# A change to a kernel

A Trainium2 kernel in Tile. Each change is traced through the code before it is run; then its result is given, and at the end why.

## The inputs

From the reference program:

~~~python
D_MODEL = 1024
BATCH = 1
SEQ = 2048
DEPTH = 1
MIX_WIDTH = D_MODEL
SB_WIDTH = D_MODEL // 2
SB_HEADS = 8
SB_HEAD_DIM = SB_WIDTH // SB_HEADS
POOL_WIDTH = MIX_WIDTH - SB_WIDTH
POOL_WINDOWS = (2, 4, 8, 16)
POOL_GROUPS = len(POOL_WINDOWS)
POOL_GROUP_DIM = POOL_WIDTH // POOL_GROUPS
IN_WIDTH = 3 * SB_WIDTH + POOL_WIDTH
D_FF = -(-8 * D_MODEL // (3 * 256)) * 256
Q_BLOCK = 128
N_MOD = 6
EPS = 1e-6
kernel_name = "hybrid_stickbreak_pool_block"
_drawn_inputs = setup_inputs
def setup_inputs(seed: int = 0) -> dict:
    key = jax.random.key(seed)
    ks = jax.random.split(key, 16)
    f32 = jnp.float32
    def nrm(k, shape, fan_in):
        return jax.random.normal(k, shape, f32) * fan_in ** -0.5
    def gain(k):
        return 1.0 + 0.05 * jax.random.normal(k, (DEPTH, D_MODEL), f32)
    return {
        "x": jax.random.normal(ks[0], (BATCH, SEQ, D_MODEL), f32),
        "c": jax.random.normal(ks[1], (BATCH, D_MODEL), f32),
        "w_cond": nrm(ks[2], (DEPTH, D_MODEL, N_MOD * D_MODEL), D_MODEL),
        "b_cond": 0.01 * jax.random.normal(ks[3], (DEPTH, N_MOD * D_MODEL), f32),
        "g_mix_pre": gain(ks[4]),
        "g_mix_post": gain(ks[5]),
        "w_in": nrm(ks[6], (DEPTH, D_MODEL, IN_WIDTH), D_MODEL),
        "w_pool": nrm(ks[7], (DEPTH, POOL_GROUPS, POOL_GROUP_DIM, POOL_GROUP_DIM), POOL_GROUP_DIM),
        "pool_scale": 1.0 + 0.1 * jax.random.normal(ks[8], (DEPTH, POOL_WIDTH), f32),
        "w_out": nrm(ks[9], (DEPTH, MIX_WIDTH, D_MODEL), MIX_WIDTH),
        "g_ffn_pre": gain(ks[10]),
        "g_ffn_post": gain(ks[11]),
        "w_gate": nrm(ks[12], (DEPTH, D_MODEL, D_FF), D_MODEL),
        "w_up": nrm(ks[13], (DEPTH, D_MODEL, D_FF), D_MODEL),
        "w_down": nrm(ks[14], (DEPTH, D_FF, D_MODEL), D_FF),
    }
def setup_inputs(seed=0):
    import zlib
    import numpy as np
    out = dict(_drawn_inputs(seed))
    spreads = {}
    factors = {'b_cond': 3.724}
    for name, (base, spread) in spreads.items():
        noise = np.random.default_rng([zlib.crc32(name.encode()), seed]).standard_normal(out[name].shape)
        drawn = base * np.exp(spread * noise) if base else spread * noise
        out[name] = __import__('jax').numpy.asarray(drawn.astype(out[name].dtype))
    for name, factor in factors.items():
        out[name] = (out[name] * factor).astype(out[name].dtype)
    return out
~~~

## The kernel

This version passes the check below. Parts that the changes do not touch are left out, as marked.

~~~python
import itertools
from contextlib import ExitStack
import concourse.bass as bass
import concourse.tile as tile
from concourse import mybir
from concourse.masks import make_identity
from concourse._compat import with_exitstack
F32 = mybir.dt.float32
F32R = mybir.dt.float32r
AF = mybir.ActivationFunctionType
ALU = mybir.AluOpType
ET = mybir.EngineType
PSUM = bass.MemoryType.PSUM
DRAM = bass.MemoryType.DRAM
P = 128
S = 2048
D = 1024
KC = D // P
HK = KC // 2
HEADS = 8
DH = 64
SBW = 512
NG = 4
DFF = 2816
NF = DFF // P
TB = 512
NTB = S // TB
NT = S // P
EPS = 1e-6
NEG = -1e30
LAG = 2
OFF = 7
# ... lines 33 to 38 stand in the diff
@with_exitstack
def block_kernel(ctx, tc, x, c, w_cond, b_cond, g_mix_pre, g_mix_post, w_in, w_pool,
                 pool_scale, w_out, g_ffn_pre, g_ffn_post, w_gate, w_up, w_down, out):
    nc = tc.nc
    xf = x[0]
    of = out[0]
    w_cond, w_in, w_out = w_cond[0], w_in[0], w_out[0]
    w_gate, w_up, w_down = w_gate[0], w_up[0], w_down[0]
    w_pool = w_pool[0]
    def raw(ap):
        return ap.bitcast(F32)
    def split(hi, lo, src, low=nc.vector):
        nc.scalar.copy(hi, src)
        low.tensor_tensor(lo, src, raw(hi), ALU.subtract)
    def rows(w):
        return w.rearrange("(kc p) n -> p kc n", p=P)
    def mm3(ps, terms, first=True, last=True):
        n = len(terms)
        for i, ((lh, ll), (rh, rl)) in enumerate(terms):
            nc.tensor.matmul(ps, lh, rh, start=first and i == 0, stop=False)
            nc.tensor.matmul(ps, lh, rl, start=False, stop=False)
            nc.tensor.matmul(ps, ll, rh, start=False, stop=last and i == n - 1)
    def open_pool(stack, name, bufs=1, side=None):
# ... lines 62 to 72 left out
    x1d = [dt(f"x1d{i}", [P, D]) for i in range(NT)]
    h2d = [dt(f"h2d{i}", [P, KC, P]) for i in range(NT)]
    ga = [{n: dt(f"ga{sb}{n}", [P, NF // 2, TB]) for n in ("a11", "a12", "s1", "s2", "s3", "s4", "a22")} for sb in range(2)]
# ... lines 76 to 78 left out
    wod = [dt(f"wod{k}", [2, P, D]) for k in range(KC)]
    gmd = dt("gmd", [P, D])
    gfd = dt("gfd", [P, D])
# ... lines 82 to 85 left out
    mods = {n: const.tile([P, KC], F32, tag=n, name=n) for n in ("am", "bm", "af", "bf")}
# ... lines 87 to 89 left out
    def rstd_of(pool, ss, name):
        v = pool.tile([P, 1], F32, tag="rs_v", bufs=2, name=f"{name}_v")
        nc.vector.tensor_scalar(v, ss, 1.0 / D, EPS, ALU.mult, ALU.add)
# ... lines 93 to 95 left out
    def modulated_t(pool, new_ps, xs, a, b, name):
        for half in range(2):
# ... lines 98 to 101 left out
            h32 = ft("tr", f"{name}_h{half}", (P, 4, P)) if pool is fx else pool.tile([P, 4, P], F32, tag="h32", bufs=4, name=f"{name}_h{half}")
            for j in range(4):
                kc = 4 * half + j
                if half:
                    nc.scalar.activation(h32[:, j, :], pt[:, j * P:(j + 1) * P], AF.Identity,
                                         bias=b[:, kc:kc + 1], scale=a[:, kc:kc + 1])
                else:
                    nc.vector.tensor_scalar(h32[:, j, :], pt[:, j * P:(j + 1) * P],
                                            a[:, kc:kc + 1], b[:, kc:kc + 1], ALU.mult, ALU.add)
            yield slice(4 * half, 4 * half + 4), h32
# ... lines 112 to 118 left out
    def psum(tag, bufs, name):
        return psp.tile([P, TB], F32, tag=tag, bufs=bufs, name=name)
    turn = [0]
    def mm_ps(name, alone=False):
        turn[0] += 1
        return z_ps(name) if turn[0] % 2 and not alone else mm_only(name)
    def bank_cycle(*tags):
        tags = itertools.cycle(tags)
        return lambda name: psum(next(tags), 1, name)
    z_ps, t_ps, av_ps, mm_only = bank_cycle("z0", "z1", "z2"), bank_cycle("w0", "w1"), bank_cycle("a0", "a1"), bank_cycle("mm")
    ident_r = c1.tile([P, P], F32R, tag="ident_r", name="ident_r")
    nc.vector.tensor_copy(ident_r, ident)
    ones = c1.tile([P, P], F32, tag="ones", name="ones")
    nc.vector.memset(ones, 1.0)
    one = ones[:, 0:1]
    ones_r = c1.tile([P, P], F32R, tag="ones_r", name="ones_r")
    nc.vector.tensor_copy(ones_r, ones)
# ... lines 136 to 145 left out
    cs = c1.tile([P, KC], F32, tag="cs", name="cs")
# ... lines 147 to 155 left out
    cond = open_pool(condst, "cond", bufs=2, side="right")
    ht = {}
    lows = []
    c_sb = cond.tile([P, KC], F32, tag="c", bufs=1, name="c_sb")
    nc.sync.dma_start(c_sb, c[0].rearrange("(p kc) -> p kc", p=P))
    vrows = cond.tile([P, P], F32, tag="vrows", bufs=1, name="vrows")
# ... lines 162 to 165 left out
    nc.scalar.activation(cs, c_sb, AF.Sigmoid)
    nc.vector.tensor_tensor(cs, cs, c_sb, ALU.mult)
# ... lines 168 to 171 left out
    def cond_load(part, kc, wc):
        nc.sync.dma_start(wc, wc_rows[:, kc, part * D:(part + 1) * D])
        return wc
    def cond_step(acc, kc, wc):
        if kc == 0:
            nc.vector.tensor_scalar_mul(acc, wc, cs[:, 0:1])
        else:
            nc.vector.scalar_tensor_tensor(acc, wc, cs[:, kc:kc + 1], acc, ALU.mult, ALU.add)
    def new_wc(name):
        return cond.tile([P, D], F32, tag="wc", bufs=4, name=name)
    def new_acc(part):
        return cond.tile([P, D], F32, tag="acc", bufs=2, name=f"acc{part}")
    def column_part(acc, part, dst):
        ps = t_ps(f"cp{part}")
        for kc in range(KC):
            nc.tensor.matmul(ps[:, kc:kc + 1], acc[:, kc * P:(kc + 1) * P], ones[:, 0:1],
                             start=True, stop=True)
        nc.vector.tensor_tensor(dst, ps[:, 0:KC], colv[:, part * KC:(part + 1) * KC], ALU.add)
    def plus_one_times(dst, g0):
        nc.vector.scalar_tensor_tensor(dst, dst, 1.0, colv[:, g0:g0 + KC], ALU.add, ALU.mult)
    def gate_part(acc, part, g_post, dst):
        hi, lo = (tokp.tile([P, D], F32R, tag=tag, name=f"gs{part}{tag}") for tag in ("xt", "xs"))
        split(hi, lo, acc)
        g = spare[:, 2 + part // 5]
        nc.sync.dma_start(g, g_post.partition_broadcast(P))
        for _ in range(4):
            yield
        for half in range(2):
            cols = slice(half * TB, (half + 1) * TB)
            ps = z_ps(f"gp{part}_{half}")
            nc.tensor.matmul(ps, ones_r, hi[:, cols], start=True, stop=False)
            nc.tensor.matmul(ps, ones_r, lo[:, cols], start=False, stop=True)
# ... lines 204 to 215 stand in the diff
                nc.scalar.mul(wc, wc, cs[:, kc:kc + 1])
                other = wc if kc == 6 else other
                if kc == 7:
                    nc.gpsimd.tensor_tensor(wc, wc, other, ALU.add)
                    last_sum[part] = wc
            if kc == 0 and part in (2, 5):
                nc.vector.tensor_tensor(acc[0:1, :], acc[0:1, :], b, ALU.add)
            yield
    def cond_end(part, acc):
# ... lines 225 to 231 stand in the diff
        else:
            column_part(acc, part, mods["bf" if part == 3 else "af"])
            if part == 4:
                plus_one_times(mods["af"], 56)
    def rest_of_cond():
        end = iter(())
        for part in (2, 3, 4, 5):
            acc = new_acc(part)
            for _ in cond_sums(part, acc):
                next(end, None)
                yield
            for _ in end:
                pass
            end = cond_end(part, acc)
        for _ in end:
            yield
    def normed_rows(tb, j, xs=None):
        t0 = tb * TB + j * P
        xt = tokp.tile([P, D], F32, tag="xt", name=f"xt{tb}_{j}")
        ss = tokp.tile([P, 1], F32, tag="ss", name=f"ss{tb}_{j}")
        if xs is None:
            xs = tokp.tile([P, D], F32, tag="xs", name=f"xs{tb}_{j}")
# ... lines 254 to 259 left out
        if tb == 1:
            return lambda: nc.scalar.mul(xs, xt, r) if j % 2 else nc.vector.tensor_scalar_mul(xs, xt, r)
        nc.vector.tensor_scalar_mul(xs, xt, r)
        return xs
    def tokens(tb, k, cols=slice(0, TB)):
        if tb == 1:
            both = ht[1][k // HK]
            return both[:, 0, k % HK, cols], both[:, 1, k % HK, cols]
        return ht[tb][0][:, k, cols], ht[tb][1][:, k, cols]
    def new_tokens(tb):
        pool = {0: ha, 2: hb, 3: ha}[tb]
        ht[tb] = (pool.tile([P, KC, TB], F32R, tag="hi", name=f"hth{tb}"),
                  pool.tile([P, KC, TB], F32R, tag="lo", name=f"htl{tb}"))
    def put_tokens(tb, j, xs):
        hi, lo = ht[tb]
        cols = slice(j * P, (j + 1) * P)
        for kcs, h32 in modulated_t(tokp, t_ps, xs, mods["am"], mods["bm"], f"x{tb}_{j}"):
            eng = nc.gpsimd if kcs.start == 0 else nc.vector
            def low(h=hi[:, kcs, cols], l=lo[:, kcs, cols], src=h32, eng=eng):
                nc.scalar.copy(h, src)
                eng.tensor_tensor(l, src, raw(h), ALU.subtract)
            lows.append(low)
            if len(lows) > 1:
                lows.pop(0)()
            yield
        if j == 3:
            lows.pop(0)()
# ... lines 287 to 294 left out
    def store_qk(tb, ps, dst, name):
        pool, tag, bufs = (tokp, "e", 2) if tb < 2 else (wst, "e", 1)
        both = pool.tile([P, 2, TB], F32R, tag=tag, bufs=bufs, name=f"{name}_{tb}")
        split(both[:, 0], both[:, 1], ps)
        nc.sync.dma_start(dst[tb].rearrange("l p t -> p l t"), raw(both))
    def pool_ops(tb, ps, g):
# ... lines 301 to 305 left out
        def take():
            if m is None:
                nc.scalar.copy(u[:, 16:], ps)
            else:
                nc.scalar.mul(u[:, 16:], ps, 1.0 / win)
                nc.scalar.copy(m, ps)
            if tb == 2:
                nc.scalar.mul(u[:, 0:16], halo[g], 1.0 / win)
# ... lines 314 to 316 left out
        yield take
        prev, step, ahead, n = u, 1, 1, 0
        while step < win:
            cur = up.tile([P, 16 + TB], F32, tag=f"us{n % 2}", name=f"us{g}_{tb}_{step}")
            yield lambda: (nc.gpsimd if attending else nc.vector).tensor_tensor(cur[:, ahead:], prev[:, ahead:],
                                                  prev[:, ahead - step:16 + TB - step], ALU.add)
            prev, step, ahead, n = cur, 2 * step, ahead + 2 * step, n + 1
        if m is None:
            m = up.tile([P, TB], F32, tag="um", name=f"um{g}_{tb}")
        def mean():
            if tb > 1:
                nc.gpsimd.tensor_tensor(m, prev[:, 16:], m, ALU.subtract)
                nc.sync.dma_start(mtd[tb][4 + g], m)
                return
            nc.vector.scalar_tensor_tensor(m, prev[:, 16:], 1.0 / win, u[:, 16:], ALU.mult, ALU.subtract)
            if tb == 0:
                first = up.tile([P, 16], F32, tag="uf", name=f"uf{g}")
                nc.vector.tensor_tensor(first[:, 0:win], prev[:, 16:16 + win], rcnt[:, 0:win], ALU.mult)
                nc.vector.tensor_tensor(m[:, 0:win], first[:, 0:win], u[:, 16:16 + win], ALU.subtract)
# ... lines 336 to 339 left out
    def run_small():
        if urgent:
            urgent.pop(0)()
        elif small:
            op = next(small[0], None)
            if op is None:
                small.pop(0)
# ... lines 347 to 350 left out
    def chunk_load(chunk, th, pair=None):
        kind, m = chunk
        nm = f"w{kind}{m}_{th}"
        w32 = wst.tile([P, KC, P], F32, tag="w32", name=f"{nm}_32")
        n0 = base[kind] + m * P
        nc.sync.dma_start(w32, rows(w_in)[:, :, n0:n0 + P])
        return (w32, *(pair or (wsp.tile([P, KC, P], F32R, tag="wh", name=f"{nm}_h"),
                                wsp.tile([P, KC, P], F32R, tag="wl", name=f"{nm}_l"))))
    def chunk_split(c, part):
        ks = slice(2 * part, 2 * part + 2)
        split(c[1][:, ks, :], c[2][:, ks, :], c[0][:, ks, :], nc.gpsimd)
    def pieces(th, chunks, tasks, loaded):
        loaded = dict(enumerate(loaded))
        todo = {}
        for n in {n: 0 for n, _ in tasks if n not in loaded}:
            at = KC * [n for n, _ in tasks].index(n)
            todo.setdefault(at + LOAD_AT[th], []).append((n, None))
            for part in range(4):
                todo.setdefault(at + SPLIT_AT[th][part], []).append((n, part))
        for at in sorted(at for at in todo if at < 0):
            for n, part in todo[at]:
                loaded[n] = chunk_load(chunks[n], th)
        for i, (n, tb) in enumerate(tasks):
            kind, m = chunks[n]
            ps = mm_ps(f"{kind}{m}_{tb}", attending)
            for k in range(KC):
                if k == 0 and th and todo.get(KC * i, [(0, 0)])[0][1] is None:
                    loaded[todo[KC * i][0][0]] = chunk_load(chunks[todo[KC * i][0][0]], th)
                    todo[KC * i].pop(0)
                w = loaded[n]
                mm3(ps, [((w[1][:, k, :], w[2][:, k, :]), tokens(tb, k))],
                    first=k == 0, last=k == KC - 1)
                for c, part in todo.get(KC * i + k, ()):
                    if part is None:
                        loaded[c] = chunk_load(chunks[c], th)
                    else:
                        chunk_split(loaded[c], part)
# ... lines 388 to 393 left out
    def take_chunk(chunk, tb, ps):
        kind, m = chunk
        if kind == "u":
            ops = pool_ops(tb, ps, m)
            urgent.append(next(ops))
            small.append(ops)
        else:
            urgent.append(lambda: store_qk(tb, ps, (qd if kind == "q" else kd)[m], f"{kind}{m}"))
    def v_pieces(wvs, pool):
        for tb in (1, 0, 2, 3):
            for j in range(4):
                ps = mm_ps(f"v{tb}_{j}")
                cols = slice(j * P, (j + 1) * P)
                for k in range(KC):
                    mm3(ps, [(tokens(tb, k, cols), (wvs[0][:, k, :], wvs[1][:, k, :]))],
                        first=k == 0, last=k == KC - 1)
                    if k == KC - 1:
                        urgent.append(lambda a=(tb, j, ps, pool): store_v(*a))
                    run_small()
                    yield
    def store_v(tb, j, ps, pool):
        ve = tokp.tile([P, HEADS, 2, DH], F32R, tag="e", bufs=2, name=f"ve{tb}_{j}")
        split(ve[:, :, 0, :], ve[:, :, 1, :], ps.rearrange("p (h d) -> p h d", d=DH))
        nc.sync.dma_start(vd[tb][j * P:(j + 1) * P], raw(ve.rearrange("p h l d -> p h (l d)")))
    def drain_small():
        while small or urgent:
            run_small()
    def weave(main, sides):
        done = [0] * len(sides)
        for n, _ in enumerate(main):
            for i, (ops, first, every) in enumerate(sides):
                if n >= first + done[i] * every:
                    done[i] += 1
                    next(ops, None)
        for ops, _, _ in sides:
            for _ in ops:
                pass
    chunks = [("q", 0), ("k", 0), ("q", 1), ("u", 0), ("k", 1), ("u", 1), ("q", 2), ("u", 2), ("k", 2),
              ("u", 3), ("q", 3), ("k", 3)]
    early = [hb.tile([P, 4, D], F32, tag=tag, name=f"early_{tag}") for tag in ("hi", "lo")]
    for g in range(NG):
        nc.gpsimd.memset(halo[g], 0.0)
    new_tokens(0)
    turned = hc.tile([P, KC, TB], F32, tag="hi", name="turned")
    wcs = hc.tile([P, 4, 2, TB], F32, tag="lo", name="wcs")
    loaded = []
    def row_load(tb, j):
        t0 = tb * TB + j * P
        nc.sync.dma_start(early[tb][:, j, :], xf[t0:t0 + P, :])
        return early[tb][:, j, :]
    ready = [row_load(0, j) for j in range(4)]
# ... lines 445 to 453 stand in the diff
            pt = t_ps(f"x0_{j}_pt{half}")
            for k in range(4):
                nc.tensor.transpose(pt[:, k * P:(k + 1) * P], ready[j][:, (4 * half + k) * P:(4 * half + k + 1) * P], ident)
            dst = turned[:, 4 * half:4 * half + 4, j * P:(j + 1) * P]
            src = pt.rearrange("p (k t) -> p k t", t=P)
            if half:
                nc.scalar.copy(dst, src)
            else:
                nc.vector.tensor_copy(dst, src)
    def sums_load(half, pair):
        two = wcs[:, pair]
        nc.sync.dma_start(two, wc_rows[:, 2 * pair:2 * pair + 2, halves[half]])
        wc = cond.tile([P, 2, TB], F32, tag="wc", bufs=4, name=f"wc1_{half}_{pair}")
        nc.sync.dma_start(wc, wc_rows[:, 2 * pair:2 * pair + 2, D + half * TB:D + (half + 1) * TB])
        return two, wc
    def sums_step(half, pair, two, wc):
# ... lines 470 to 498 stand in the diff
        nc.vector.scalar_tensor_tensor(am, am, 1.0, colv[:, 48 + 4 * half:52 + 4 * half], ALU.add, ALU.mult)
    def modulate(tb, kc, src):
        hi, lo = tokens(tb, kc)
        a, b = mods["am"][:, kc:kc + 1], mods["bm"][:, kc:kc + 1]
# ... lines 503 to 509 stand in the diff
    def turn1(kc):
        pt = t_ps(f"x1_{kc}")
        for j in range(4):
            nc.tensor.transpose(pt[:, j * P:(j + 1) * P], early1[j][:, kc * P:(kc + 1) * P], ident)
        modulate(1, kc, pt)
    first_ps = {}
    first_banks = {(0, 0): mm_only, (0, 1): av_ps, (1, 1): av_ps}
    def first_products(n, tb, *ks):
# ... lines 518 to 525 stand in the diff
    for pair in range(4):
        turn_rows(pair)
        sums_step(0, pair, *coming[pair])
    loaded += [chunk_load(chunks[n], 0) for n in range(2)]
    early1 = [row_load(1, j) for j in range(4)]
    coming = [sums_load(1, pair) for pair in range(2)]
    loaded.append(chunk_load(chunks[2], 0, [tokp.tile([P, KC, P], F32R, tag="xs", name=f"third{n}") for n in "hl"]))
    coming += [sums_load(1, pair) for pair in range(2, 4)]
    ht[1] = [hb.tile([P, 2, HK, TB], F32R, tag="hi", name="ht1a")]
# ... lines 535 to 540 stand in the diff
    first_products(0, 0, 0, 1)
    scales = [normed_rows(1, 0, early1[0]), normed_rows(1, 1, early1[1])]
    chunk_split(loaded[1], 0)
    chunk_split(loaded[1], 1)
    modulate0(2, 3)
    scales += [normed_rows(1, 2, early1[2]), normed_rows(1, 3, early1[3])]
    first_products(1, 0, 0, 1)
    first_products(0, 0, 2, 3)
    chunk_split(loaded[1], 2)
    chunk_split(loaded[1], 3)
    for scale in scales:
# ... lines 552 to 561 stand in the diff
    turn1(3)
    first_products(2, 0, 2, 3)
    sums_step(1, 2, *coming[2])
    first_products(0, 1, 0, 1)
    first_products(1, 1, 0, 1)
    sums_step(1, 3, *coming[3])
    first_products(0, 1, 2, 3)
    sums_end(1)
    first_products(1, 1, 2, 3)
    modulate0(4, 5)
    chunk_split(loaded[2], 2)
    chunk_split(loaded[2], 3)
    modulate0(6, 7)
    first_products(2, 1, 0, 1, 2, 3)
    ht[1].append(hc.tile([P, 2, HK, TB], F32R, tag="lo", name="ht1b"))
    loaded.append(chunk_load(chunks[3], 0, [tokp.tile([P, KC, P], F32R, tag="xt", name=f"fourth{n}") for n in "hl"]))
    for ks in ((4, 5), (6, 7)):
        for n in range(3):
            first_products(n, 0, *ks)
            if n < 2:
                turn1(ks[n])
            run_small()
    spare = hc.tile([P, 4, D], F32, tag="hi", name="spare")
    rest = rest_of_cond()
    for n in range(3):
        for ks in ((4, 5), (6, 7)):
            first_products(n, 1, *ks)
            run_small()
            next(rest)
            if n < 2:
                chunk_split(loaded[3], 2 * n + ks[0] // 6)
# ... lines 593 to 598 stand in the diff
                    pool.tile([P, KC, SBW], F32R, tag="wvl", bufs=1, name="wvl")))
        for j in range(4):
            cols = slice(j * P, (j + 1) * P)
            w32 = spare[:, j].rearrange("p (k n) -> p k n", k=KC)
            nc.sync.dma_start(w32, rows(w_in)[:, :, 2 * SBW + j * P:2 * SBW + (j + 1) * P])
            yield
            for part in range(4):
                ks = slice(2 * part, 2 * part + 2)
# ... lines 607 to 613 stand in the diff
        p32 = spare[:, 0].rearrange("p (k n) -> p k n", k=KC)
        nc.sync.dma_start(p32[:, 0:NG], w_pool.rearrange("g p n -> p g n"))
        yield
        for g in range(NG):
            wp.append([pool.tile([P, P], F32R, tag=f"wp{n}{g}", bufs=1, name=f"wp{n}{g}") for n in "hl"])
            pt = t_ps(f"wpt{g}")
            nc.tensor.transpose(pt[:, 0:P], p32[:, g], ident)
            nc.vector.tensor_scalar_mul(p32[:, g], pt[:, 0:P], colv[:, 64 + g:65 + g])
            yield
            split(*wp[g], p32[:, g])
            yield
    def out_weight_ops():
        w32 = hc.tile([P, KC, TB], F32, tag="hi", name="wo32")
        parts = hc.tile([P, 2, 4, TB], F32R, tag="lo", name="wo_parts")
        jobs = [(k, half) for k in (4, 5, 6, 7, 0, 1, 2, 3) for half in range(2)]
# ... lines 629 to 631 left out
        def store(i):
            k, half = jobs[i]
            for l in range(2):
                nc.sync.dma_start(wod[k][l][:, half * TB:(half + 1) * TB], raw(parts[:, l, i % 4]))
        for i in range(4):
            load(i)
        for _ in range(4):
            yield
        pss = {}
        for i in range(len(jobs) + 1):
            if i < len(jobs):
                split(parts[:, 0, i % 4], parts[:, 1, i % 4], w32[:, i % KC], (nc.gpsimd, nc.vector)[i % 2])
# ... lines 644 to 648 left out
            if i in pss:
                split(parts[:, 0, (i - 2) % 4], parts[:, 1, (i - 2) % 4], pss[i])
                store(i - 2)
                yield
            if i and jobs[i - 1][0] >= 4:
                pss[i + 1] = av_ps(f"wf{i}")
                mm3(pss[i + 1], [(wp[jobs[i - 1][0] - 4], (parts[:, 0, (i - 1) % 4], parts[:, 1, (i - 1) % 4]))])
# ... lines 656 to 658 left out
    def first_filler_ops():
        for part in range(4):
            chunk_split(first_filler, part)
# ... lines 662 to 668 left out
    def block_loads(h, tb):
# ... lines 670 to 675 left out
        for l in range(2):
            half = slice(l * DH, (l + 1) * DH)
            nc.sync.dma_start(raw(qt[half]), qd[hp][tb][:, r, :].rearrange("l d t -> d l t"))
            nc.sync.dma_start(raw(kt[half]), kd[hp][tb][l, r, :])
        nc.sync.dma_start(raw(vt), vd[tb][:, h, :].rearrange("(b p) e -> p b e", p=P))
# ... lines 681 to 683 left out
    def weights_step(u, i):
        h, tb, sc = u
# ... lines 686 to 689 left out
        z = z_ps(f"z{nm}")
# ... lines 691 to 699 left out
        scans.append((u, i, pr, sg, L, nm))
    def scan_step(u, i, pr, sg, L, nm):
        diag = u[1] == u[2]
        carry = carries.pop(i, None)
# ... lines 704 to 714 left out
        wss.setdefault(u, []).append(w)
    def turn_step(u, b):
        h, tb, sc = u
# ... lines 718 to 725 left out
        split(wh[:, lo0:], wl[:, lo0:], wt[:, lo0:])
        return wh, wl, lo0
    def values_step(u, b, wh, wl, lo0):
        h, tb, sc = u
        hp, j = h // 2, h % 2
        first = sc == tb and b == 0
        last = sc == 0 and b == 3
        if first:
# ... lines 734 to 736 left out
        nc.tensor.matmul(av[:, lo0:], vb, wh[:, lo0:], start=first, stop=False)
        nc.tensor.matmul(av[:, lo0:], vb, wl[:, lo0:], start=False, stop=last)
        if last:
            end = (h, tb) == (HEADS - 1, NTB - 1)
            o1 = (up if end else wsp).tile([P, TB], F32, tag="um" if end else "o1", bufs=1, name=f"o1_{h}_{tb}")
            nc.scalar.copy(o1, av)
# ... lines 743 to 745 left out
        h, tb, sc = u
# ... lines 747 to 752 left out
    def fillers():
        yield from pieces(1, chunks, tasks, [first_filler])
        while small or urgent:
# ... lines 756 to 767 left out
    for _ in range(START):
# ... lines 769 to 771 left out
    idle = psum("z2", 1, "idle")
    nc.vector.memset(idle, 0.0)
    z_ps, t_ps, av_ps, mm_only = bank_cycle(*('z0', 'z1')), bank_cycle(*('w0', 'w1', 'a1')), bank_cycle(*('a0',)), bank_cycle(*('mm',))
# ... lines 775 to 783 left out
    def mix_load(T):
        tb, cols = T // 4, slice((T % 4) * P, (T % 4 + 1) * P)
# ... lines 786 to 799 left out
    def mix_split(T, m32):
        mh = wsp.tile([P, KC, P], F32R, tag="wh", name=f"mh_{T}")
        ml = wsp.tile([P, KC, P], F32R, tag="wl", name=f"ml_{T}")
        for half in range(2):
            ks = slice(4 * half, 4 * half + 4)
            split(mh[:, ks], ml[:, ks], m32[:, ks])
        return T, mh, ml
    def mix_products(T, mh, ml):
        pss = []
        for nh in range(2):
            cs2 = slice(nh * TB, (nh + 1) * TB)
            pss.append(f_ps(f"mix{T}_{nh}"))
            for k in range(KC):
                mm3(pss[nh], [((mh[:, k, :], ml[:, k, :]), (wo[k][0][:, cs2], wo[k][1][:, cs2]))],
                    first=k == 0, last=k == KC - 1)
# ... lines 815 to 829 left out
    for n in range(len(steps) + OFF):
        if len(waiting) > LAG:
            values_step(*waiting.pop(0))
# ... lines 833 to 840 left out
        if n >= OFF:
            u, b = steps[n - OFF]
            waiting.append((u, b, *turn_step(u, b)))
# ... lines 844 to 848 left out
        for pool, here in ((hb, not wo and taken >= HB_FREE), (ha, len(wo) == 4 and fill is None)):
            if here:
                hi, lo = (pool.tile([P, 4, D], F32R, tag=tag, name=f"wo_{pool.name}{tag}")
# ... lines 852 to 871 left out
    NTS = SBT // P
    HF = NF // 2
    used = [0]
    def operand(name):
        used[0] += 1
        pool = fx if fx is not None and used[0] % (RB + 1) == 0 else ring
        return [pool.tile([P, TB], F32R, tag=f"w{n}", bufs=1 if pool is fx else RB, name=f"{name}_{n}") for n in "hl"]
# ... lines 879 to 883 left out
    def put(ops, n, cols, src, low=nc.vector):
# ... lines 885 to 914 left out
    def put_h2(T, xs, pool=None):
        i, second = T % NTS % HK, T % NTS >= HK
        cols = slice(i * P, (i + 1) * P)
        for kcs, h32 in modulated_t(pool or op, f_ps, xs, mods["af"], mods["bf"], f"f{T}"):
# ... lines 919 to 938 left out
    class Step:
        def __init__(self, pairs, split, mm, take=()):
            self.pairs, self.split, self.mm, self.take, self.ahead = pairs, split, mm, list(take), []
    def quarters(w32):
        return [w32[:, i, k:k + HK, :].rearrange("p k n -> p (k n)") for i in (0, 1) for k in (0, HK)]
    def matrix(kind, src, sb, j, take):
# ... lines 945 to 953 left out
        def s3():
            st["s3"] = ft("sr", f"{name}_s3")
            nc.gpsimd.tensor_tensor(st["s3"], st["a11"], st["s1"], ALU.subtract)
        def s1():
            nc.gpsimd.tensor_tensor(st["s1"], st["s1"], st["a22"], ALU.add)
        def s2():
            st["s2"] = ft("sr", f"{name}_s2")
            nc.gpsimd.tensor_tensor(st["s2"], st["s1"], st["a11"], ALU.subtract)
        def s4():
            st["s4"] = ft("sr", f"{name}_s4")
            nc.gpsimd.tensor_tensor(st["s4"], st["a12"], st["s2"], ALU.subtract)
        def plus(tag, ps, rest):
            t = ft("tr" if turn_back else tag, f"{tag}{name}")
            nc.vector.tensor_tensor(t, ps, rest, ALU.add)
            return t
        def take_p1(ps):
            st["p1"] = ft("tr" if turn_back else "cu" if sb == j == 0 and kind == "u" else "p1", f"p1{name}")
            nc.scalar.copy(st["p1"], ps)
# ... lines 972 to 975 left out
        def take_p5(ps):
            take(1, 1, ps, st["u3"])
            st["u4"] = plus("u4", ps, st["u2"])
        def step(w, t, after):
            def split_w():
                h, l = operand(f"{name}_{w}")
                split(h, l, st[w])
                st[w + "r"] = [x.rearrange("p (k n) -> p k n", k=HK) for x in (h, l)]
            def mm():
                st["ps"] = ps = f_ps(f"{t}_{name}")
                (wh, wl), (th, tl) = st[w + "r"], ops[t]
                mm3(ps, [((wh[:, k, :], wl[:, k, :]), (th[:, k, :], tl[:, k, :])) for k in range(HK)])
                return ps
            s = Step(1, split_w, mm)
            s.take = [(1, lambda: after(s.ps))]
            return s
        r = [step("a11", "b11", take_p1),
             step("a12", "b21", lambda ps: take(0, 0, ps, st["p1"])),
# ... lines 994 to 996 left out
             step("a22", "t4", lambda ps: take(1, 0, ps, st["u3"])),
             step("s4", "b22", lambda ps: take(0, 1, ps, st["u4"]))]
        short = 3 if turn_back and kind == "g" else 5
        r[0].ahead = [(5 if short == 3 else 8, load), (short, s3), (short, s1),
                      (short - 1, s2), (-4 if sb == j == 0 else 1, s4)]
        return r
    def gate_up(sb, j):
        ss = {}
        def take_gate(i, tb, ps, rest):
            s = ss[i, tb] = ft("s", f"s{sb}_{j}_{i}{tb}")
            nc.vector.tensor_tensor(s, ps, rest, ALU.add)
            nc.scalar.activation(s, s, AF.Silu)
        def keep(n, s):
            nc.sync.dma_start(ga[sb][n][:, j, :], s)
        def take_up(i, tb, ps, rest):
            s = ss[i, tb]
            u = ft("cu", f"cu{sb}_{j}_{i}{tb}")
            nc.vector.tensor_tensor(u, ps, rest, ALU.add)
# ... lines 1015 to 1020 left out
            nc.gpsimd.tensor_tensor(s3, a11, s, ALU.subtract)
            keep("s3", s3)
            nc.gpsimd.tensor_tensor(s, s, a22, ALU.add)
            keep("s1", s)
            nc.gpsimd.tensor_tensor(s2, s, a11, ALU.subtract)
            keep("s2", s2)
            nc.gpsimd.tensor_tensor(s4, a12, s2, ALU.subtract)
# ... lines 1028 to 1030 left out
        if sb == 0 and j > 0:
            for i, at in [(j - 1, {HF - 2: 7, HF - 1: 1}.get(j, 10))] + [(j, 9)] * (j == HF - 1):
                for n, op in zip((8, 5, 4, 2, 0), down_sums(i)):
                    r[at].ahead.append((n, op))
        return r
    def combine(eng, b11, b12, b21, b22):
        for n, t, x, y, op in (("t3", b12, b22, b12, ALU.subtract), ("t2", b11, b12, b11, ALU.add),
                               ("t1", b22, b22, b11, ALU.subtract), ("t4", b21, b21, b11, ALU.subtract)):
            eng.tensor_tensor(t, x, y, op)
            yield n, t
    def down_sums(j):
        st = []
        def load():
            for i, n0 in ((j, 0), (j, TB), (j + HF, 0), (j + HF, TB)):
                st.append(ft("tr", f"wd{i}_{n0}"))
                nc.sync.dma_start(st[-1], w_down[i * P:(i + 1) * P, n0:n0 + TB])
            st.append(combine(nc.gpsimd, *st))
# ... lines 1048 to 1051 left out
    def raw_tokens(tags, sb, i):
        r = []
        for n, tag in enumerate(tags):
# ... lines 1055 to 1057 left out
            r.append(t)
        return r
    def late_operands():
        slots = ["tr"] * 4 + ["gs"] * 3 + ["u4"]
        todo = [(n, i) for n in LATE for i in range(HK)]
        raw = []
        def load():
            if len(raw) < len(todo):
                n, i = todo[len(raw)]
                t = ft(slots[len(raw) % len(slots)], f"{n}{i}_raw", (P, HK, P))
                nc.sync.dma_start(t, lated[n][i] if n in lated else h2d[HK + i][:, HK:KC, :])
                raw.append(t)
        for _ in slots:
            load()
        for m, (n, i) in enumerate(todo):
            put(ops, n, slice(i * P, (i + 1) * P), raw[m])
# ... lines 1074 to 1077 left out
        put_h2(*late.pop(0), fx)
        yield
    def token_operands():
        raw = raw_tokens(["sr"] * 4, 1, 0)
        yield
        for i in range(HK):
            cols = slice(i * P, (i + 1) * P)
            b11, b12, b21, b22 = raw
            for n, t in (("b11", b11), ("b21", b21), ("b22", b22)):
                put(ops, n, cols, t)
                yield
            for n, t in combine(nc.gpsimd, *raw):
                yield
                put(ops, n, cols, t)
            if i + 1 < HK:
                raw = raw_tokens(["sr"] * 4, 1, i + 1)
                yield
    def down(sb, dn):
# ... lines 1096 to 1099 left out
        def start():
            st["gf"] = gf = ft("gf", f"gf{sb}", (P, D))
            nc.sync.dma_start(gf, gfd)
            st["ss"] = dn().tile([P, NTS, 2], F32, tag="fss", bufs=1, name=f"fss{sb}")
            for n in ("v", "u"):
                st[n] = [ft(slots.pop(0), f"y{sb}_{n}{i}") for i in range(HK)]
        def add_block(ps, i, j, g, w):
            cols = slice(i * P, (i + 1) * P)
            mm3(ps, [((g[0][:, cols], g[1][:, cols]), w)], first=j == 0, last=j == HF - 1)
        def phase(n, a, b, parts, held=0):
            if b[0] == "b":
                src = wd_rows[b[1] == "2"][:, :, (b[2] == "2") * TB:][:, :, 0:TB]
            else:
                src = td[b]
            ph = {}
            QF = 3 if n == "p1" else 4
# ... lines 1116 to 1122 stand in the diff
                    nc.sync.dma_start(t[:, 0:m], ga[sb][a][:, j:j + m, :])
                def load_w():
                    ph["w", j] = t = ft("tr", f"w{name}")
                    nc.sync.dma_start(t, src[:, j, :])
# ... lines 1127 to 1136 stand in the diff
                def mm():
                    if j == 0:
                        ph["ps"] = [f_ps(f"dn{sb}{n}_{i}") for i in range(HK)]
                    for i in range(HK):
                        add_block(ph["ps"][i], i, j, *ph[j])
                s = Step(2, split_gw, mm)
                if j % QF == 0:
                    s.ahead.append((5, load_g))
                s.ahead.append((5, load_w))
# ... lines 1146 to 1156 stand in the diff
                        for j in range(HF - held, HF):
                            add_block(ph["ps"][i], i, j, *ph[j])
                    after = [(i, f) for f in parts[:2]] + ([(i - 1, parts[3])] if i else []) + [(i, parts[2])]
                    after += [(i, parts[3])] * (i == HK - 1)
                    return Step(0, lambda: None, mm, [(1, lambda i=i, f=f: f(i, ph["ps"][i])) for i, f in after])
                r += [tail(i) for i in range(HK)]
            return r
        def add(t, ps, rest):
            nc.vector.tensor_tensor(t, ps, rest, ALU.add)
        def half_done(t, row, half, junk, eng=nc.gpsimd):
            nc.scalar.activation(junk, t, AF.Square, accum_out=st["ss"][:, row, half:half + 1])
            eng.tensor_tensor(t, t, st["gf"][:, half * TB:(half + 1) * TB], ALU.mult)
        def row_tile(tag, kind, row):
            if not sb:
                return ft(tag, f"{kind}{sb}_{row}{tag}")
            return dn().tile([P, TB], F32, tag=f"{kind}{tag}", bufs=NTS, name=f"{kind}{sb}_{row}{tag}")
        def fetch(row):
            st["x1", row] = [row_tile(tag, "x1b", row) for tag in ("cu", "s")]
            for half, t in enumerate(st["x1", row]):
                nc.sync.dma_start(t, x1d[sb * NTS + row][:, half * TB:(half + 1) * TB])
            if not sb:
                st["c", row] = c = ft("gs", f"cr{row}")
                nc.sync.dma_start(c, f0d[row])
        def norm(row):
            r = st["ss"][:, row, 0:1]
            nc.vector.tensor_tensor(r, r, st["ss"][:, row, 1:2], ALU.add)
            nc.vector.tensor_scalar(r, r, 1.0 / D, EPS, ALU.mult, ALU.add)
            nc.gpsimd.tensor_tensor(r, r, mhalf, ALU.pow)
        def finish(row, c):
            r = st["ss"][:, row, 0:1]
            T = sb * NTS + row
            x1 = st["x1", row]
            for half in (1, 0):
                if half or sb and row == HK - 1:
                    nc.vector.scalar_tensor_tensor(c[half], c[half], r, x1[half], ALU.mult, ALU.add)
                else:
                    nc.scalar.mul(c[half], c[half], r)
                    nc.gpsimd.tensor_tensor(c[half], c[half], x1[half], ALU.add)
                nc.sync.dma_start(of[T * P:(T + 1) * P, half * TB:(half + 1) * TB], c[half])
        def first_half(row, ps, rest):
            c = st["c", row] = row_tile("gs", "c", row)
            add(c, ps, rest)
        def first_half_done(row, ps):
            c = st["c", row]
            half_done(c, row, int(row >= HK), ps)
            if not sb:
                nc.sync.dma_start(f0d[row], c)
        def p1(i, ps):
            nc.scalar.copy(st["u"][i], ps)
# ... lines 1206 to 1211 left out
        def p6(i, ps):
            add(st["u"][i], ps, st["u"][i])
        def p7(i, ps):
            add(st["v"][i], ps, st["u"][i])
# ... lines 1216 to 1222 left out
        def p4(i, ps):
            add(st["v"][i], ps, st["v"][i])
# ... lines 1225 to 1244 left out
        r[0].ahead.append((0, start))
# ... lines 1246 to 1248 left out
    def halves():
# ... lines 1250 to 1254 left out
        def last():
# ... lines 1256 to 1258 left out
        for sb in range(2):
            for j in range(HF):
                r += gate_up(sb, j)
            d = down(sb, lambda sb=sb: pools[sb])
            d[0].ahead.insert(0, (0, last if sb else switch))
# ... lines 1264 to 1268 left out
    ahead = {}
    for n, s in enumerate(steps):
        for k, do in s.ahead:
            ahead.setdefault(max(n - k, -1), []).append(do)
    split_to = 0
    def split_up_to(n):
        nonlocal split_to
        while split_to < len(steps) and sum(s.pairs for s in steps[n:split_to + 1]) <= PAIRS:
            steps[split_to].split()
            split_to += 1
    late = []
    def produce(T):
        nonlocal fx, split_to
        if T == SEQUENCE[-1]:
            ahead[-1].pop(0)()
            while split_to < 2:
                steps[split_to].split()
                split_to += 1
        if T not in mixed:
            for _ in mix_products(*mix_split(*mix_add(*mix_load(T)))):
                pass
# ... lines 1290 to 1292 left out
    for n, T in enumerate(SEQUENCE):
        late.append((T, after_mix(T)))
        if T != SEQUENCE[-1]:
            produce(SEQUENCE[n + 1])
        if len(late) > 1:
            put_h2(*late.pop(0))
# ... lines 1299 to 1305 left out
    for do in ahead.pop(-1):
        do()
    for n, s in enumerate(steps):
        for do in ahead.get(n, []):
            do()
        s.ps = s.mm()
        split_up_to(n)
        for do in takes.pop(n, []):
# ... lines 1314 to 1328 left out
def kernel(**inputs):
# ... lines 1330 to 1334 left out
    for name in _INS:
        a = _np.ascontiguousarray(inputs[name])
        arrays[f"in_{name}_dram"] = a
        args.append(nc.dram_tensor(f"in_{name}_dram", a.shape, mybir.dt.from_np(a.dtype), kind="ExternalInput").ap())
# ... lines 1339 to 1343 left out
~~~

## The check

Each version is built for the chip and then run in the instruction-level simulator with its race detector on. The run must end, and the outputs must be finite and agree with the reference within bounds. A version can fail by a data race, a semaphore race, a deadlock, NaN or inf, wrong values, a read of memory that it has not written, or a refusal by the build. The simulator fills memory that was never written with NaN and refuses most reads of bytes that still belong to an earlier tile. Tile gives a tile its slot at its first write; tiles of one tag take their slots in the order in which the code first writes them, while other ready work may be reordered; a deadlock over slots is found when the kernel is built. The race detector takes semaphore waits and drains, with what follows from them, as order. Queue order serves between TensorE's matmuls and transposes, except in the row-tile case below; on another engine it does not order a compute instruction's write after an earlier compute instruction's read, whatever the distance. It also counts as data races, when nothing orders them, two engines on one PSUM bank and 32-partition quadrant, reads included; two matmuls from different row tiles of one tiling mode into one bank and quadrant; and two Pool instructions in which different Q7 cores both read or both write the same 16 partitions, the cores being counted from each operand's start partition. A wait on an engine's compute instruction covers its earlier compute instructions. Most reads of SBUF or PSUM bytes last written under another tensor's name are refused, padding included.

## Change 1, to the kernel above

~~~diff
--- before.py
+++ after.py
@@ -33,6 +33,7 @@
 PRB = 6
 FT = {"sr": 4, "p1": 1, "u2": 2, "u3": 2, "u4": 1, "cu": 2, "s": 6, "gs": 3, "tr": 4, "gf": 1}
 PAIRS, HELD = 6, 4
+HELD_AT = (20, 12)
 RB = PAIRS - 1
 LOAD_AT = (-20, -8)
 SPLIT_AT = ((-14, -11, -8, -5), (-8, -6, -4, -2))
@@ -204,12 +205,16 @@
             nc.vector.tensor_tensor(g[:, cols], g[:, cols], ps, ALU.mult)
         nc.sync.dma_start(dst, g)
     last_sum = {}
+    ahead_wc, coming_wc = [(part, kc) for part in (2, 3, 4, 5) for kc in range(KC)], []
     def cond_sums(part, acc):
         if part in (2, 5):
             b = cond.tile([1, D], F32, tag="brow", bufs=1, name=f"br{part}")
             nc.sync.dma_start(b, b_cond[0:1, part * D:(part + 1) * D])
         for kc in range(KC):
-            wc = cond_load(part, kc, new_wc(f"wc{part}_{kc}") if kc < 6 else spare[:, kc - 6])
+            while ahead_wc and len(coming_wc) <= 4:
+                p, k = ahead_wc.pop(0)
+                coming_wc.append(cond_load(p, k, new_wc(f"wc{p}_{k}") if k < 6 else spare[:, k - 6]))
+            wc = coming_wc.pop(0)
             if kc < 6:
                 cond_step(acc, kc, wc)
             else:
@@ -225,7 +230,7 @@
         yield
         yield
         nc.vector.tensor_tensor(acc, acc, last_sum.pop(part), ALU.add)
-        for _ in range(1 if part in (2, 5) else 4):
+        for _ in range(1 if part in (2, 5) else 6):
             yield
         if part in (2, 5):
             yield from gate_part(acc, part, *((g_mix_post, gmd) if part == 2 else (g_ffn_post, gfd)))
@@ -445,9 +450,9 @@
     for j in range(4):
         normed_rows(0, j, ready[j])
     acc0 = new_acc(0)
-    sums = z_ps("am")
+    sums = [z_ps("am")]
     row = cond.tile([1, TB], F32, tag="brow", bufs=1, name="am_row")
-    acc1 = cond.tile([P, 2, TB], F32, tag="acc", bufs=2, name="acc1")
+    acc1 = cond.tile([P, D], F32, tag="acc", bufs=2, name="acc1")[:, 0:TB]
     halves = [slice(half * TB, (half + 1) * TB) for half in range(2)]
     def turn_rows(j):
         for half in range(2):
@@ -470,29 +475,21 @@
         for kk in range(2):
             kc = 2 * pair + kk
             cond_step(acc0[:, halves[half]], kc, two[:, kk])
-            if not half:
-                nc.tensor.matmul(sums[0:1, :], cs[:, kc:kc + 1], wc[:, kk], start=kc == 0, stop=kc == KC - 1)
-            elif not kk:
-                cond_step(acc1[:, 0], kc, wc[:, kk])
+            if not half or kk:
+                nc.tensor.matmul(sums[half][0:1, :], cs[:, kc:kc + 1], wc[:, kk], start=kc == half, stop=kc == KC - 1)
             else:
-                nc.scalar.mul(wc[:, kk] if pair else acc1[:, 1], wc[:, kk], cs[:, kc:kc + 1])
-                if pair:
-                    nc.gpsimd.tensor_tensor(acc1[:, 1], acc1[:, 1], wc[:, kk], ALU.add)
+                cond_step(acc1, kc, wc[:, kk])
     def sums_end(half):
         ks = slice(4 * half, 4 * half + 4)
-        if not half:
-            nc.scalar.copy(row, sums[0:1, :])
-        else:
-            nc.vector.tensor_tensor(acc1[:, 0], acc1[:, 0], acc1[:, 1], ALU.add)
+        nc.scalar.copy(row, sums[half][0:1, :])
         ps = t_ps(f"am_columns{half}")
         for kc in range(4 * half, 4 * half + 4):
             nc.tensor.matmul(ps[:, KC + kc:KC + kc + 1], acc0[:, kc * P:(kc + 1) * P], ones[:, 0:1], start=True, stop=True)
         for kc in range(4 * half, 4 * half + 4):
             cols = slice(kc % 4 * P, (kc % 4 + 1) * P)
             if half:
-                nc.tensor.matmul(ps[:, kc:kc + 1], acc1[:, 0, cols], ones[:, 0:1], start=True, stop=True)
-            else:
-                nc.tensor.matmul(ps[:, kc:kc + 1], row[0:1, cols], ones[0:1, 0:1], start=True, stop=True)
+                nc.tensor.matmul(ps[:, kc:kc + 1], acc1[:, cols], ones[:, 0:1], start=True, stop=False)
+            nc.tensor.matmul(ps[:, kc:kc + 1], row[0:1, cols], ones[0:1, 0:1], start=not half, stop=True)
         am, bm = mods["am"][:, ks], mods["bm"][:, ks]
         nc.vector.tensor_tensor(bm, ps[:, KC + 4 * half:KC + 4 * half + 4], colv[:, ks], ALU.add)
         nc.vector.tensor_tensor(am, ps[:, ks], colv[:, KC + 4 * half:KC + 4 * half + 4], ALU.add)
@@ -503,7 +500,7 @@
         h32 = tokp.tile([P, TB], F32, tag="h32", bufs=4, name=f"h{tb}_{kc}")
         nc.scalar.activation(hi, src, AF.Identity, bias=b, scale=a)
         nc.vector.tensor_scalar(h32, src, a, b, ALU.mult, ALU.add)
-        (nc.gpsimd, nc.vector)[kc % 2].tensor_tensor(lo, h32, raw(hi), ALU.subtract)
+        (nc.gpsimd, nc.vector)[kc % 2 or (tb, kc) == (0, 0)].tensor_tensor(lo, h32, raw(hi), ALU.subtract)
     def modulate0(*ks):
         for kc in ks:
             modulate(0, kc, turned[:, kc, :])
@@ -518,8 +515,13 @@
         if (n, tb) not in first_ps:
             first_ps[n, tb] = first_banks.get((n, tb), z_ps)(f"first{n}_{tb}")
         ps = first_ps[n, tb]
-        for k in ks:
-            mm3(ps, [((loaded[n][1][:, k, :], loaded[n][2][:, k, :]), tokens(tb, k))], first=k == 0, last=k == KC - 1)
+        if ks == (0, 1):
+            for part in range(3):
+                for k in ks:
+                    nc.tensor.matmul(ps, loaded[n][1 + part % 2][:, k, :], tokens(tb, k)[part // 2], start=k == part == 0, stop=False)
+        else:
+            for k in ks:
+                mm3(ps, [((loaded[n][1][:, k, :], loaded[n][2][:, k, :]), tokens(tb, k))], first=k == 0, last=k == KC - 1)
         if ks[-1] == KC - 1:
             take_chunk(chunks[n], tb, ps)
     coming = [sums_load(0, pair) for pair in range(4)]
@@ -535,6 +537,7 @@
     chunk_split(loaded[0], 0)
     chunk_split(loaded[0], 1)
     sums_end(0)
+    sums.append(psum("z0", 1, "am_late"))
     chunk_split(loaded[0], 2)
     chunk_split(loaded[0], 3)
     modulate0(0, 1)
@@ -552,10 +555,10 @@
         scale()
     sums_step(1, 0, *coming[0])
     first_products(1, 0, 2, 3)
+    chunk_split(loaded[2], 0)
+    chunk_split(loaded[2], 1)
     turn1(0)
     turn1(1)
-    chunk_split(loaded[2], 0)
-    chunk_split(loaded[2], 1)
     sums_step(1, 1, *coming[1])
     first_products(2, 0, 0, 1)
     turn1(2)
@@ -593,6 +596,8 @@
     tasks = [(n, tb) for n in range(3, len(chunks)) for tb in range(2)]
     wvs = []
     def v_weight_ops():
+        for _ in rest:
+            pass
         condst.close()
         pool = open_pool(pro, "wv", bufs=2, side="right")
         wvs.extend((pool, pool.tile([P, KC, SBW], F32R, tag="wvh", bufs=1, name="wvh"),
@@ -607,7 +612,7 @@
                 split(wvs[1][:, ks, cols], wvs[2][:, ks, cols], w32[:, ks, :])
                 yield
     weave(pieces(0, chunks, tasks, loaded),
-          [(rest, 0, 2.9), (v_weight_ops(), 104, 1.9)])
+          [(rest, 0, 3.2), (v_weight_ops(), 112, 1.6)])
     drain_small()
     def pool_map_ops():
         pool = wvs[0]
@@ -1116,7 +1121,7 @@
             def chunk(j):
                 name = f"{sb}{n}_{j}"
                 def load_g():
-                    m = min(QF, HF - j)
+                    m = min(QF, HF - held - j)
                     t = (ring, fx)[len(quads) % 2].tile([P, 4, TB], F32, tag="w32", bufs=1, name=f"g{name}")
                     quads.append(t)
                     ph["gq", j // QF] = t
@@ -1127,10 +1132,7 @@
                 def split_gw():
                     pairs = []
                     for kind, s in (("g", ph["gq", j // QF][:, j % QF, :]), ("w", ph["w", j])):
-                        if j >= HF - held:
-                            pair = [dn().tile([P, TB], F32R, tag=f"{kind}k{l}", bufs=held, name=f"{kind}{name}{l}") for l in "hl"]
-                        else:
-                            pair = operand(f"{kind}{name}")
+                        pair = operand(f"{kind}{name}")
                         split(*pair, s)
                         pairs.append(pair)
                     ph[j] = pairs
@@ -1146,11 +1148,24 @@
                 if j == HF - 1:
                     s.take = [(1 + m + (i if n == "p3" and m < 2 else 2 * i), lambda i=i, f=f: f(i, ph["ps"][i]))
                               for i in range(HK) for m, f in enumerate(parts)]
-                if held and j >= HF - held:
-                    s.mm = lambda: None
-                    s.take = []
                 return s
-            r = [chunk(j) for j in range(HF)]
+            def held_load():
+                for kind, rows_of in (("g", ga[sb][a]), ("w", src)):
+                    ph[kind] = t = dn().tile([P, held, TB], F32, tag=f"{kind}k", bufs=1, name=f"{kind}k{sb}{n}")
+                    nc.sync.dma_start(t, rows_of[:, HF - held:, :])
+            def held_chunk(j):
+                def split_gw():
+                    ph[j] = [[dn().tile([P, TB], F32R, tag=f"{kind}k{l}", bufs=held, name=f"{kind}{sb}{n}_{j}{l}") for l in "hl"]
+                             for kind in "gw"]
+                    for kind, pair in zip("gw", ph[j]):
+                        split(*pair, ph[kind][:, j - HF + held, :])
+                s = Step(0, lambda: None, lambda: None)
+                m = j - HF + held
+                s.ahead.append((HELD_AT[1] + j - 2 * m, split_gw))
+                if m == 0:
+                    s.ahead.append((HELD_AT[0] + j, held_load))
+                return s
+            r = [held_chunk(j) if j >= HF - held else chunk(j) for j in range(HF)]
             if held:
                 def tail(i):
                     def mm():
~~~

### Trace

1. Hunks in order.
- `HELD_AT = (20, 12)` is a new constant.
- `cond_sums` takes `wc` from `coming_wc`, a queue loaded ahead (tag "wc", 4 slots, and `spare[:, 0:2]`).
- `cond_end` has 6 yields instead of 4 for parts 3 and 4.
- `sums` becomes a list, and `acc1` a [P, TB] slice of a [P, D] tile of tag "acc".
- `sums_step` and `sums_end` send odd kc of half 1 through PE into `sums[1]`, then `row`.
- `modulate` moves one subtraction to VectorE.
- `first_products` reorders its terms for ks (0, 1).
- `am_late` is taken on bank z0.
- `chunk_split(loaded[2], 0)` and `1` move before `turn1(0)`.
- `v_weight_ops` exhausts `rest` first, and the weave rates change.
- In `down`, held chunks get tiles "gk" and "wk" [P, 4, TB], and `load_g` has a shorter m.

2. Prefetch depth. At (2,0) the `while ... len(coming_wc) <= 4` loop loads (2,0) to (2,4), then one is popped. Trip i afterwards loads item i+4. Could five "wc" tiles over 4 slots deadlock? `wc2_4` needs the slot of `wc2_0`, whose only reader is `cond_step(acc, 0, wc)`, later in the code. That step needs the DMA of `wc2_0`, `cs` and an acc slot. acc2 takes the slot of acc0, last read in `sums_end(1)`. None of these depends on `wc2_4`, so the step is schedulable and releases the slot. No cycle forms. The last trips find `ahead_wc` empty: 32 loads, 32 pops.

3. Does a prefetch overwrite `spare` before its reader in code order? (3,6) into `spare[:, 0]` is issued at (3,2); the part-2 reader of `spare[:, 0]` is the GpSimd add at (2,7), earlier. (3,7) into `spare[:, 1]` is issued at (3,3). `last_sum[2]` is `spare[:, 1]`, read after two yields of `cond_end`. `next(end, None)` runs after the bodies of kc 0, 1 and 2, so that addition is issued at the end of trip (3,2), one trip before the load. (3,6) is issued just before that addition but touches column 0 only. The same spacing holds for parts 4 and 5. `gate_part` uses columns 2 and 3. The margin is one trip, and it is enough.

4. First use of `spare`: `spare = hc.tile(...)` precedes the first `next(rest)`. It takes the slot of `turned`, last read by `modulate0(6, 7)`, issued earlier. Closed.

5. Cond_end with 6 yields: 2 + 6 = 8, equal to the 8 calls during the next part; then `for _ in end: pass` runs `column_part`. The next `new_acc` is first written only after that, so two acc slots suffice. `gs2xt` needs a slot of tag "xt", which the `fourth` pair holds through products 0 to 15 (tasks 0 and 1). Call 12 of `rest` falls at n = 3.2 * 5 = 16, after those products. That suspicion finds nothing.

6. v weights: at n = 112 about 41 calls of `rest` have been made and the remainder is drained. `condst.close()` then follows every cond access, and the `spare[:, j]` loads follow the part-5 gate. The generator is suspended, not running, when drained. 20 yields at 1.6 fit the remaining 32 products, and weave drains leftovers.

7. Bank of `am_late`: z_ps gave z0 to "am"; first1_0 gets z1, first2_0 z2, first2_1 z0. First writes on z0: am, am_late in `sums_step(1, 0)`, first2_1 after `sums_end(1)`. am is last read by the copy in `sums_end(0)`. The order is consistent with the code.

8. Algebra of half 1. pair 0, kk 0: `cond_step(acc1, 0, ...)` initialises. kk 1: kc = 1, `start=kc == half` is true. Then kc = 3 and 5 accumulate, and 7 stops. Even kc sit in acc1 and odd in `sums[1]`, all eight covered once. Half 0 starts at kc 0. `row` is read under its own name: `brow` for part 2 is first written after `sums_end(1)`. The second write of `row` is ordered after the half-0 reads by the tracked dependency.

9. Accumulation over column kc: acc1 matmul with start, then `row` matmul with `start=not half`, which is false. A start clears bits for the whole bank, so could the start of kc 5 slip between the two matmuls of kc 4, if `row` is late? The Trainium skill states that matmuls start and complete in program order, so issue order decides. Both write one PSUM tile and bank, and for two TensorE instructions on a bank Tile keeps queue order; the pair therefore stays together. K = 128 against K = 1 are different tiling modes, both starting at row 0, so they are not different row tiles of one mode. In half 0 the same two shapes already meet in one bank. This is the riskiest ordering of the change.

10. `(gpsimd, vector)[kc % 2 or (tb, kc) == (0, 0)]` gives indices 1, True or False, all valid. The operands are in SBUF.

11. first_products for (0, 1): part 0 is hi·hi, part 1 is lo·hi (`part // 2` = 0), part 2 is hi·lo. `start=k == part == 0` is true once, on the first matmul issued. Nothing stops here; a later `mm3` stops at k = 7. Chunks 0, 1 are split and modulated before each call, and for n = 2 the splits moved earlier.

12. Held chunks, HF = 11, held = 4, j = 7 to 10. `load_g` with QF 4: j = 0 gives m = 4, j = 4 gives 3; reads go only to j = 6. With QF 3: 3, 3, 1. With held 0 nothing changes. `held_load` runs at base + 7 - 27 = base - 20; splits at base - 12, -10, -8, -6. Each split follows the load and precedes the tails. Column j - 7 is 0 to 3. `rows_of[:, 7:, :]` has 4 rows of [P, TB], matching the tile.

13. Is base - 20 before the writes of ga, or before the dn pool opens? Which phase is held stands in lines left out. The tail needs four parts with `parts[3]`, as a finishing phase after the other products would have, and each phase is at least 11 steps. On that reading base - 20 lies inside `down`, after `r[0]` and the `keep` calls. For other readings the lines are not printed.

14. Operand ring: held steps never used `operand`. Their pairs go from 2 to 0, so outstanding pairs stay at most PAIRS = 6 = 5 ring + 1 fx. Held h/l tags keep 4 slots each and are written once per phase. Names such as `g{sb}{n}_7h` and `gk{sb}{n}` do not collide. `s.ps = s.mm()` returning None is harmless with an empty take.

15. Space: gk and wk add 8 KiB each, 16 KiB in dn. dn then has about 48 (rows) + 32 (held pairs) + 16 = 96 KiB, against the operand tiles that the unseen `last` seems to free (seven pairs of 16 KiB, 112 KiB). The total cannot be formed fully; the shown numbers leave room.

16. Weighing: no fault is found. The riskiest new access is the `row` accumulation in `sums_end(1)`, closed by same-bank queue order on PE; next are the (3,7) load into `spare[:, 1]`, closed by the third `next(end)`, and the 16 KiB of dn space. The forecast is that the version will pass, with residual doubt on unseen space and on the held phase's position.

Verdict before the run: it passes the check (chance of passing: 82 in 100).

### Result

The version passed the check.

## Why change 1 passed

A near version read memory that it had not written, or went out of bounds:

~~~text
RuntimeError: Attempt to read data for psum tensor first2_1_662 (id: 23) accessed memory that's potentially conflicting with
  - am_late_443 (line 121, id: 12)
~~~

From that version to this one:

~~~diff
--- before.py
+++ after.py
@@ -522,5 +522,5 @@
         else:
             for k in ks:
-                mm3(ps, [((loaded[n][1][:, k, :], loaded[n][2][:, k, :]), tokens(tb, k))], first=False, last=k == KC - 1)
+                mm3(ps, [((loaded[n][1][:, k, :], loaded[n][2][:, k, :]), tokens(tb, k))], first=k == 0, last=k == KC - 1)
         if ks[-1] == KC - 1:
             take_chunk(chunks[n], tb, ps)
~~~

The most exposed place is bank z0. This change puts `am_late` on it with `sums.append(psum("z0", 1, "am_late"))`. `z_ps` had given z0 to `am`, z1 to `first1_0` and z2 to `first2_0`, so `first2_1` also falls on z0.

The `am_late` matmuls write `sums[1][0:1, :]` and leave the written-bits of those columns set. The only call that opens `first2_1` is `first_products(2, 1, 0, 1, 2, 3)`. Its `ks` is not `(0, 1)`, so it takes the `else` branch. There `first=k == 0` gives its first matmul `start`. The Trainium skill (PSUM) says that such a matmul clears the bits and overwrites, while one without it adds wherever a bit is set.

The near version passes `first=False` in that one line. Its message names exactly this pair: a read of `first2_1` that met bytes of `am_late`. The other five first tiles enter through `ks == (0, 1)`, whose own `start=k == part == 0` starts them; for them the `else` branch has only k ≥ 2.

On a chip. No chip run of this version is shown, and a pass in the simulator leaves that open.

The trace in hindsight. The forecast was right, but no step tested the line that decides. Step 7 correctly put `am_late` before `first2_1` on z0. Step 11 examined only "first_products for (0, 1)" and passed over the four-k call in the `else` branch, the one the near version breaks.

Step 6 is false in "The generator is suspended, not running, when drained". `rest` has 32 + 2 + 1 + 4 = 39 yields. By n = 112 it has had 6 + 36 = 42 calls, so it is already finished and the drain does nothing.

Steps 13 and 15 rested on left-out lines (which phase is held, what `last` frees). The pass settles both doubts for the build and the simulator. Step 9's remark on tiling modes was a guess.

To carry over. When a change adds a tile to a PSUM bank that a later accumulation group reuses and splits that group's code into branches, run every call's argument tuple through the branches and confirm that the group's first matmul carries `start`.
